# A change to a kernel

A Trainium2 kernel in raw Bass. Each change is traced through the code before it is run; then its result is given, and at the end why.

## The inputs

From the reference program:

~~~python
D_MODEL = 1024
BATCH = 1
SEQ = 256
DEPTH = 2
DEC_BATCH = 8
DEC_SEQ = 1
PAST_LEN = 256
PAGE_SIZE = 128
N_A_LAYERS = DEPTH // 2
N_B_LAYERS = DEPTH - N_A_LAYERS
N_DENSE = (DEPTH + 1) // 2
N_MOE = DEPTH // 2
GLA_HEADS = 4
GLA_KEY_DIM = D_MODEL // 2
GLA_VAL_DIM = D_MODEL
GLA_DK = GLA_KEY_DIM // GLA_HEADS
GLA_DV = GLA_VAL_DIM // GLA_HEADS
GLA_GATE_RANK = 16
GLA_GATE_NORM = 16.0
GLA_CHUNK = 64
GLA_IN_DIM = 2 * GLA_KEY_DIM + 2 * GLA_VAL_DIM + GLA_GATE_RANK
SB_HEADS = 16
SB_HEAD_DIM = D_MODEL // SB_HEADS
SB_QBLOCK = 128
SB_BIAS_INIT = -7.0
D_FF = 2816
N_EXPERTS = 8
TOP_K = 2
D_FF_EXPERT = 3584
EPS = 1e-6
kernel_name = "yoco_gla_stickbreaking_adaln_decoder_step"
~~~

The reference program's inputs, by name, type and shape:

~~~text
x_prompt: float32 [1, 256, 1024]
x_sample: float32 [8, 1, 1024]
cache_k: float32 [20, 128, 16, 64]
cache_v: float32 [20, 128, 16, 64]
state_gla: float32 [1, 8, 4, 128, 256]
page_table: int32 [8, 2]
c_prompt: float32 [1, 1024]
c_sample: float32 [8, 1024]
ada_w: float32 [2, 1024, 6144]
ada_b: float32 [2, 6144]
norm_mix: float32 [2, 1024]
norm_ffn: float32 [2, 1024]
gla_w_in: float32 [1, 1024, 3088]
gla_w_gate2: float32 [1, 16, 512]
gla_b_gate: float32 [1, 512]
gla_norm: float32 [1, 256]
gla_w_out: float32 [1, 1024, 1024]
kv_norm: float32 [1024]
kv_ada_w: float32 [1024, 2048]
kv_ada_b: float32 [2048]
kv_w: float32 [1024, 2048]
sb_w_q: float32 [1, 1024, 1024]
sb_b: float32 [1, 16]
sb_w_out: float32 [1, 1024, 1024]
ffn_w_gate_up: float32 [1, 1024, 5632]
ffn_w_down: float32 [1, 2816, 1024]
moe_w_router: float32 [1, 1024, 8]
moe_b_router: float32 [1, 8]
moe_w_gate_up: float32 [1, 8, 1024, 7168]
moe_w_down: float32 [1, 8, 3584, 1024]
final_norm: float32 [1024]
final_ada_w: float32 [1024, 2048]
final_ada_b: float32 [2048]
~~~

## The kernel

This version passes the check below. Parts that the changes do not touch are left out, as marked.

~~~python
from contextlib import ExitStack
import concourse.bass as bass
from concourse import mybir
ALU = mybir.AluOpType
ACT = mybir.ActivationFunctionType
AX = mybir.AxisListType
F32 = mybir.dt.float32
F32R = mybir.dt.float32r
U32 = mybir.dt.uint32
I32 = mybir.dt.int32
P = 128
D = 1024
KC = D // P
TP = 256
NB = 8
T = TP + NB
TT = 3
TOK = [P, P, NB]
NC9 = 1 + NB
STRIP = 32
STRIPS = P // STRIP
GH, DK, DV, C = 4, 128, 256, 64
NCH = TP // C
HALF = C // 2
GR = 16
SH, SD = 16, 64
PAGES = 2
FF, FE, NE = 2816, 3584, 8
FFC, FEC = FF // P, FE // P
DOWN_ROWS = -(-FFC // KC)
EPS = 1e-6
EXP_CAP = 43.0
S0 = 4
RING = 3
UNITS = 4
QUART = 1024
AHEAD = UNITS - 1
CAP = 128
TURN_ROWS_AT, SPLIT_ROWS_AT, GATE_ROWS_AT = 66, 70, 40
TILE = 4096
MIX0, FFN0, MIX1, KV, FFN1, FINAL = range(6)
IN_GLA, IN_GLA_OUT, IN_FFN, IN_Q, IN_KV, IN_SB_OUT = range(6)
IN_OF = {FFN0: IN_FFN, MIX1: IN_Q, KV: IN_KV}
SHORT, SHORT_IN = list(IN_OF), list(IN_OF.values())
LONG_NO = {MIX0: 0, FFN1: 1, FINAL: 2}
ROOT_NO = {MIX0: 0, FFN0: 1, MIX1: 2, FFN1: 3, FINAL: 4}
SHIFT = {MIX0: 0, FFN0: 24, KV: 96, MIX1: 48, FFN1: 72, FINAL: 112}
SCALE = {MIX0: 8, FFN0: 32, KV: 104, MIX1: 56, FFN1: 80, FINAL: 120}
GAIN = {MIX0: 0, FFN0: 16, KV: 32, MIX1: 8, FFN1: 24, FINAL: 40}
GATE = {MIX0: 16, FFN0: 40, MIX1: 64, FFN1: 88}
GLA_GAIN, GLA_BIAS, VEC_B = 48, 50, 54
ADA_ORDER = [*range(16), *range(24, 28), *range(16, 24), *range(28, 32)]
ADA_GROUPS = ((0, (0, 1)), (4, (2, 3)), (16, (4, 5)), (18, (4, 5)), (20, (6, 7)), (22, (6, 7)), (28, (2, 3)))
BEHIND_SUMS = {FFN0: 16, MIX1: 18, KV: 20}
ADA_STARTS = [start for start, _ in ADA_GROUPS]
ADA_BANKS = [[banks for start, banks in ADA_GROUPS if start <= i][-1][i % 2] for i in range(len(ADA_ORDER))]
ADA_NEEDED = {MIX0: 4, FFN0: 12, MIX1: 16, KV: 20, FFN1: 26, FINAL: 32}
STREAM = ([("ada", i) for i in range(4)] + [("gla_in", i) for i in range(6)] + [("ada", i) for i in range(4, 16)]
# ... lines 59 to 65 left out
TILE_AT = {k: n for n, k in enumerate(STREAM)}
STAYS = {("k_cache", 1): ("k_cache", 0), ("kv", 3): ("kv", 1)}
SLOT_AT, BEFORE = [], []
# ... lines 69 to 71 left out
BASE = SLOT_AT[-1] + 1
LAST_IN = [max(n for n, s in enumerate(SLOT_AT) if s == (BASE + j) % RING) for j in range(RING)]
PER_E = 21
WORK = 13 * 1024 + 96
WORK3 = WORK - 3 * P - SH
SPLIT = [t for t in STREAM if t[0] not in ("k_cache", "v_cache", "ada")]
UNIT_AT = {t: 4 * n for n, t in enumerate(SPLIT)}
LATE = [UNIT_AT[kind, 0] + m for kind in ("gla_in", "gla_out", "sb_out") for m in range(AHEAD)]
NU = 4 * len(SPLIT)
BLOCKS = ([("gla_in", i) for i in range(24)] + [("gla_out", i) for i in range(8)] + [("ffn_up", i) for i in range(44)]
          + [("ffn_down", i) for i in range(8)] + [("sb_q", i) for i in range(8)] + [("kv", i) for i in range(16)]
          + [("sb_out", i) for i in range(8)])
BLOCK_AT = {k: n for n, k in enumerate(BLOCKS)}
BY_ACT = ("gla_in", "kv", "sb_q")
NEVER = -1.0e30
Q_ROWS = 3
PAGES_DURING = {1: (0, 0), 2: (0, 1), 3: (1, 0), 4: (1, 1), 7: (0, 2), 8: (0, 3), 9: (1, 2), 10: (1, 3), 13: (0, 4),
                14: (0, 5), 15: (1, 4)}
PAGES_AFTER = ((1, 5), (0, 6), (0, 7), (1, 6), (1, 7))
ADA_DURING = {0: 22, 1: 23, 3: 24, 4: 25, 6: 26, 7: 27}
OWN_DURING = {2: 0, 3: 1, 5: 2, 6: 3}
TURNS = [(t, q) for q in range(4) for t in range(TT)]
TURN_AFTER = {5: 0, 6: 1, 7: 2, 9: 3, 10: 4, 11: 5, 13: 6, 14: 7, 15: 8}
def build(nc, A, O, cap=CAP):
    y_prompt, y_sample, k_prompt, v_prompt, gla_prompt, k_sample, v_sample, gla_sample = O
    ctx = ExitStack()
    with ctx:
        def sb(name, shape, dt=F32):
            return ctx.enter_context(nc.sbuf_tensor(name, shape, dt))
        def sem(name):
            return ctx.enter_context(nc.semaphore(name))
        ring = [sb(f"ring{i}", [P, TILE]) for i in range(RING)]
        x = sb("x", [P, KC, T])
        h = sb("h", [P, KC, T])
        w_hi = [sb(f"w_hi{i}", [P, QUART], F32R) for i in range(UNITS)]
        w_lo = [sb(f"w_lo{i}", [P, QUART], F32R) for i in range(UNITS)]
        mod = sb("mod", [P, P, NC9])
        gain = sb("gain", [P, 6, KC, NC9])
        vec_a = sb("vec_a", [P, P])
        vec_b = sb("vec_b", [P, VEC_B])
        rstd = sb("rstd", [P, T])
        ea = sb("ea", [P, GH, NB])
        top_i = sb("top_i", [P, TT, 8], U32)
        most = sb("most", [P, 1], I32)
        w_router = sb("w_router", [P, KC, NE])
        sb_bias = sb("sb_bias", [P, SH])
        router_bias = sb("router_bias", [P, NE])
        ident = sb("ident", [P, P])
        ones = sb("ones", [P, P])
        neg_after = sb("neg_after", [P, P])
        before = sb("before", [P, P])
        neg_ones = sb("neg_ones", [P, P])
        upto = sb("upto", [P, C])
        tiny = sb("tiny", [P, 1])
        of_sample = sb("of_sample", [P, NB])
        iota = sb("iota", [P, P])
        tmp8 = sb("tmp8", [P, KC, NB])
        c_pad = sb("c_pad", [P, KC, STRIP])
        ada_row = sb("ada_row", [P, 2, 512])
        psum = ctx.enter_context(nc.psum_tensor("psum", [P, 8 * 512], F32))
        pb = [psum[:, i * 512:(i + 1) * 512] for i in range(8)]
        stages = ctx.enter_context(ExitStack())
        def st_sb(stage, name, shape, dt=F32):
            return stage.enter_context(nc.sbuf_tensor(name, shape, dt))
        hh = st_sb(stages, "hh", [P, KC, T], F32R)
        hl = st_sb(stages, "hl", [P, KC, T], F32R)
        stage = ExitStack()
        big = st_sb(stage, "big", [P, 24, T])
        work = st_sb(stage, "work", [P, WORK])
        stage.close()
        def piece(at, shape, work=work):
            n = 1
            for s in shape[1:]:
                n *= s
            v = work[0:shape[0], at:at + n]
            if len(shape) == 3:
                v = v.rearrange("p (a b) -> p a b", a=shape[1])
            if len(shape) == 4:
                v = v.rearrange("p (a b c) -> p a b c", a=shape[1], b=shape[2])
            return v, at + n
        crow, at = piece(0, [NC9, D])
        csilu, at = piece(at, [NC9, D])
        at = 0
        la, at = piece(at, [P, GH, T])
        q_pad, _ = piece(0, [P, GH, NB * STRIP])
        t_abs, _ = piece(at, [P, GH, T])
        ke, _ = piece(at, [P, GH, TP])
        at += GH * T
        s0 = [piece(at + i * GH * DV, [P, GH, DV])[0] for i in range(S0)]
        cum, at = piece(at, [P, 32, HALF])
        qd, at = piece(at, [P, 32, HALF])
        kd, at = piece(at, [P, 32, HALF])
        qo, at = piece(at, [P, 16, HALF])
        ko, at = piece(at, [P, 16, HALF])
        qe, at = piece(at, [P, GH, TP])
        dec, at = piece(at, [P, 16])
        w_gate2, _ = piece(at, [GR, GH * DK])
        wr, _ = piece(at + GH * DK, [P, KC, GR])
        at += GH * DK + KC * GR
        rT, at = piece(at, [GR, T])
        ktok, at = piece(at, [P, 2, GH * DK])
        st, at = piece(at, [P, 8, C])
        state = []
        for i in range(2):
            v, at = piece(at, [P, GH, DV])
            state.append(v)
        k_rows, at = piece(at, [P, NB, DK])
        restart, _ = piece(at, [P, TP])
        rows_kv, at = piece(at, [P, 3 * P])
        ss_o, at = piece(at, [P, 2 * GH + 1])
        assert at <= WORK, at
        o_s, _ = piece(at - (2 * GH + 1) - 3 * P - NB * DK, [P, DV])
        flat = lambda v: v.rearrange("p a b -> p (a b)")
        state += [flat(big[:, 0:8, :])[:, i * GH * DV:(i + 1) * GH * DV].rearrange("p (g v) -> p g v", g=GH) for i in range(2)]
        o_tok = flat(big[:, 8:16, :])[:, 0:2 * D].rearrange("p (t d) -> p t d", t=2)
        vtok = flat(h[:])[:, 0:2 * D].rearrange("p (t d) -> p t d", t=2)
        xtok = big[:, :, :].rearrange("p a b -> p (a b)")[:, 0:TT * D].rearrange("p (t d) -> p t d", t=TT)
        stage = ExitStack()
        act_hi = st_sb(stage, "act_hi", [P, FFC, T], F32R)
        act_lo = st_sb(stage, "act_lo", [P, FFC, T], F32R)
        silu_a = st_sb(stage, "silu_a", [P, 2, T])
        act32 = st_sb(stage, "act32", [P, 2, T])
        zero_rows = st_sb(stage, "zero_rows", [P, D])
        stage.close()
        stage = ExitStack()
        kvq = st_sb(stage, "kvq", [P, 24, T])
        work3 = st_sb(stage, "work3", [P, WORK3])
        kvtok, at = piece(0, [P, TT, 2 * D], work3)
        q_row, at = piece(at, [P, D], work3)
        q_rows = [h[:].rearrange("p k t -> p (k t)")[:, i * D:(i + 1) * D] for i in range(2)] + [q_row]
        p_buf, at = piece(at, [P, 2, 2, 384], work3)
        l_buf, at = piece(at, [P, 2, 2, 384], work3)
        zs, at = piece(at, [P, PAGES, NB, STRIP], work3)
        ls, at = piece(at, [P, PAGES, NB, SH], work3)
        own_v, at = piece(at, [P, 8, SD], work3)
        qs_tok, at = piece(at, [NB, D], work3)
        own, at = piece(at, [P, 8], work3)
        sel_own, at = piece(at, [P, STRIPS], work3)
        rows_s = pb[4][:, TP:TP + KC * NB].rearrange("p (k b) -> p k b", b=NB)
        assert at <= WORK3, at
        never = st_sb(stage, "never", [P, P], F32R)
        ident_r = st_sb(stage, "ident_r", [P, P], F32R)
        sixty_fourth = st_sb(stage, "sixty_fourth", [P, P], F32R)
        bias_r = st_sb(stage, "bias_r", [P, SH], F32R)
        stage.close()
        q_scratch = nc.dram_tensor("q_scratch", [NB, D], F32)[:]
        routed = nc.dram_tensor("routed", [NE * T, D], F32)[:]
        expert_out = nc.dram_tensor("expert_out", [NE * CAP, D], F32)[:]
        expert_gated = nc.dram_tensor("expert_gated", [NE * CAP, D], F32)[:]
        last_rows = nc.dram_tensor("last_rows", [3, D], F32)[:]
        stages.close()
        stage = ExitStack()
        gate_tok = st_sb(stage, "gate_tok", [P, TT, NE])
        chosen = st_sb(stage, "chosen", [P, TT, NE])
        pos = st_sb(stage, "pos", [P, TT, NE])
        logit = st_sb(stage, "logit", [P, TT, NE])
        top = st_sb(stage, "top", [P, TT, 8])
        hit = st_sb(stage, "hit", [P, TT, NE])
        top_f = st_sb(stage, "top_f", [P, TT, 8])
        e2 = st_sb(stage, "e2", [P, 8])
        w1 = st_sb(stage, "w1", [P, 8])
        w2 = st_sb(stage, "w2", [P, 8])
        hit2 = st_sb(stage, "hit2", [P, TT, NE])
        slot_f = st_sb(stage, "slot_f", [P, TT, NE])
        slot_of_hit = st_sb(stage, "slot_of_hit", [P, 2, TT, NE])
        slot_sum = st_sb(stage, "slot_sum", [P, 2 * TT])
        row_of = st_sb(stage, "row_of", [P, 2 * TT], U32)
        row_back = st_sb(stage, "row_back", [P, 2 * TT], U32)
        lg8 = st_sb(stage, "lg8", [NE, T])
        h_tok = st_sb(stage, "h_tok", [P, TT, D])
        gathered = ExitStack()
        x_tok = st_sb(gathered, "x_tok", [P, 2, D])
        row_bc = st_sb(gathered, "row_bc", [P, 3, D])
        xe_rows = st_sb(gathered, "xe_rows", [CAP, D])
        xe_hi = st_sb(gathered, "xe_hi", [P, KC, CAP], F32R)
        xe_lo = st_sb(gathered, "xe_lo", [P, KC, CAP], F32R)
        at_hi = st_sb(gathered, "at_hi", [P, FEC, CAP], F32R)
        at_lo = st_sb(gathered, "at_lo", [P, FEC, CAP], F32R)
        silu_e = st_sb(gathered, "silu_e", [CAP, 512])
        act_e = st_sb(gathered, "act_e", [CAP, 512])
        y_e = st_sb(gathered, "y_e", [CAP, D])
        y_g = st_sb(gathered, "y_g", [CAP, D])
        gate_s = st_sb(gathered, "gate_s", [NB, 2, NB])
        square_sum = st_sb(gathered, "square_sum", [P, 2])
        squares_s = st_sb(gathered, "squares_s", [P, NB])
        gathered.close()
        last_kept = y_g[0:KC, 0:3 * P]
        back = [ring[0][:, t * 2 * D:(t + 1) * 2 * D].rearrange("p (c d) -> p c d", c=2) for t in range(2)]
        back.append(ring[1][:, 0:2 * D].rearrange("p (c d) -> p c d", c=2))
        gate_bc = st_sb(stage, "gate_bc", [P, NE, T])
        gateT = st_sb(stage, "gateT", [NE, T])
        silu_m = st_sb(stage, "silu_m", [P, 2, T])
        gated = st_sb(stage, "gated", [P, 2, T])
        act_m = st_sb(stage, "act_m", [P, FEC, T])
        stage.close()
        stage = ExitStack()
        ytok = st_sb(stage, "ytok", [P, TT, D])
        stage.close()
        def sel(b):
            return ident[0:NB, b:b + 1].to_broadcast([NB, P])
        S = {}
        def named(*names):
            for n in names:
                S[n] = sem(n)
        named("consts", "c_zero", "small_loaded", "c_loaded", "x_loaded", "vec_turned", "vec_kept",
              "c_silu", "c_turned", "c_kept",
              "x_turned", "x_kept", "hi_ready", "lo_ready", "unit_used", "ada_done", "ada_copied", "ada_turned",
              "ada_kept", "gains_ready", "squared", "ss_done", "ms_ready", "root_ready", "scaled", "h_ready", "hs_ready",
              "hh_ready", "hsh_ready", "hsl_ready", "hl_ready", "kept_act", "kept_dve", "silu_done", "act_step", "dve_step",
              "r_done", "r_kept", "out_gates", "gate_done", "log_sig", "args_ready", "exps_ready", "decayed",
              "scores_done", "scores_kept",
              "v_turned", "v_kept", "o_done", "o_scaled", "o_root", "o_rstd", "u_done", "state_ready", "kvs_turned", "kvs_kept", "k_rows_ready",
              "q_pad_ready", "outer_done", "o_turned", "o_gated", "o_hi", "os_scaled", "os_turned",
              "s_updated", *(f"s0_{what}{i}" for i in range(S0) for what in ("loaded", "stored")),
              "os_done", "state_stored", "act_ready", "act_hi_ready", "kv_turned",
              "kv_kept", "kv_stored", "qs_turned", "qs_kept", "q_stored", *(f"q_row{i}_loaded" for i in range(Q_ROWS)),
              "att_consts", "bias_ready", "z_s_ready",
              "prod0_ready", "prod1_ready", "z_done", "soft_ready",
              "l_ready", "rc_done", "p_exp", "pv_done", "abs_s", "soft_s", "l_s", "rcs_done", "args_s",
              "exps_s", "opv_done", "own_ready", "os_done_all", "os_hi", "os_lo", "logits_done",
              "gates_exp", "gates_exp_done", "gates_ready", "count_done", "most_ready", "h_tok_turned", "h_tok_kept",
              "lg_kept", "lg_turned", "routed_zero", "rows_placed", "rows_sent", "expert_rows",
              "last_sent", "last_spread", "y_e_sent", "y_back0", "y_back1", "y_back2",
              "xe_turned", "xe_hi_ready",
              "xe_lo_ready", "gate_up_kept", "e_silu", "turned", "at_hi_ready", "at_lo_ready", "y_e_kept",
              "down_part", "gateT_done", "gateT_kept", "gbc_done", "gbc_kept", "gate_half_done",
              "pair_done", "pair_silu", "pair_kept", "gated_ready", "down_done", "down_kept", "experts_done",
              "y_turned", "y_kept", "y_stored")
        for general, sparse in (("gateT_done", "once_turned"),
                             ("gateT_kept", "once_kept"),
                             ("gbc_done", "last_gains"),
                             ("gbc_kept", "y_kept_free"),
                             ("gate_half_done", "y_g_kept"),
                             ("pair_done", "x_final"),
                             ("pair_silu", "root_final"),
                             ("pair_kept", "y_final"),
                             ("gated_ready", "back_turned"),
                             ("down_done", "ss_s"),
                             ("down_kept", "sum_s"),
                             ("experts_done", "hs_final"),
                             ("y_turned", "root_s"),
                             ("y_kept", "hs_turned")):
            S[sparse] = S[general]
        loaded = [sem(f"ring_loaded{i}") for i in range(RING)]
        lands, count = [], [0] * RING
        for n, (kind, i) in enumerate(STREAM):
            count[SLOT_AT[n]] += 64 if kind in ("k_cache", "v_cache") else 32 if kind == "ffn_up" else 16
            lands.append(count[SLOT_AT[n]])
        LAND0 = list(count)
        def read_out(kind, i):
            if kind == "k_cache":
                return S["z_s_ready"], 2 * i + 2
            if kind == "v_cache":
                return S["opv_done"], STRIPS * (i + 1)
            if kind == "ada":
                return S["ada_done"], STRIPS * (i + 1)
            return S["lo_ready"], UNIT_AT[kind, i] + 4
        def quarter(raw, kind, j, ks=4):
            if kind == "up":
                return raw[:].rearrange("p (k c) -> p k c", c=512)[:, 2 * j:2 * j + 2, :]
            if kind == "down":
                return raw[:, j * D:(j + 1) * D].unsqueeze(1)
            if kind == "ffn_up":
                return raw[:].rearrange("p (k s c) -> p k s c", k=KC, s=2)[:, :, j % 2, j // 2 * P:(j // 2 + 1) * P]
            if kind == "ffn_down":
                return raw[:].rearrange("p (k c) -> p k c", k=KC)[:, 0:ks, j * P:(j + 1) * P]
            return raw[:].rearrange("p (k c) -> p k c", k=KC)[:, :, j * P:(j + 1) * P]
        def unit(v, kind, n, ks=4):
            k, c = {"up": (2, 512), "down": (1, D), "ffn_down": (ks, P)}.get(kind, (KC, P))
            return v[n % UNITS][:, 0:k * c].rearrange("p (k c) -> p k c", k=k)
        def chunks_of(kind, i):
            return min(KC, FFC - KC * (i % DOWN_ROWS)) if kind == "ffn_down" else 4
        empt, a_n, d_n = [], 0, 0
        for kind, i in BLOCKS:
            if kind in BY_ACT:
                a_n += 1
                empt.append(("kept_act", a_n))
            elif kind == "ffn_up":
                d_n += i % 2
                empt.append(("kept_dve", d_n + 1 - i % 2))
            else:
                d_n += 1
                empt.append(("kept_dve", d_n))
        block = ctx.enter_context(nc.Block())
        def slot(kind, i):
            return ring[SLOT_AT[TILE_AT[kind, i]]]
        def landed(eng, kind, i):
            n = TILE_AT[kind, i]
            eng.wait_ge(loaded[SLOT_AT[n]], lands[n])
        def expert_landed(eng, it, j):
            n = (BASE + j) % RING
            eng.wait_ge(loaded[n], it * (PER_E // RING * 16) + (LAND0[n] + 16 * (j // RING + 1)))
        def cols8(tile, n=512):
            return tile[:, 0:KC * n].rearrange("p (k c) -> p k c", k=KC)
        def rows(w, lo, n, c0=0, c1=D):
            return w[lo:lo + n * P, c0:c1].rearrange("(k p) c -> p k c", p=P)
        @block.sync
        def _(eng):
            eng.dma_start(crow[0:1, :], A["c_prompt"]).then_inc(S["c_loaded"], 16)
            eng.dma_start(crow[1:NC9, :], A["c_sample"]).then_inc(S["c_loaded"], 16)
            pages = {}
            for n, (kind, i) in enumerate(STREAM):
                dst, landing = ring[SLOT_AT[n]], loaded[SLOT_AT[n]]
                if kind == "ada" and 4 <= i < 4 + NB * PAGES:
                    b, page = (i - 4) // PAGES, (i - 4) % PAGES
                    pages[b, page] = eng.value_load(A["page_table"][b:b + 1, page:page + 1], min_val=0,
                                                    max_val=A["cache_k"].shape[0] - 1)
                if BEFORE[n] is not None:
                    eng.wait_ge(*read_out(*STREAM[BEFORE[n]]))
                if kind in ("k_cache", "v_cache"):
                    cache = A["cache_k" if kind == "k_cache" else "cache_v"].rearrange("n s h d -> n s (h d)")
                    for j in range(4):
                        b, page = 2 * i + j // 2, j % 2
                        eng.dma_start(dst[:, j * D:(j + 1) * D], cache[pages[b, page]]).then_inc(landing, 16)
                    continue
                c = i * 512
                if kind == "ada":
                    o = ADA_ORDER[i]
                    w, c = ((A["ada_w"][o // 12], (o % 12) * 512) if o < 24 else
                            (A["kv_ada_w"], (o - 24) * 512) if o < 28 else (A["final_ada_w"], (o - 28) * 512))
                    eng.dma_start(cols8(dst), rows(w, 0, KC, c, c + 512)).then_inc(landing, 16)
                elif kind == "ffn_up":
                    w = A["ffn_w_gate_up"][0].rearrange("(k p) (s c) -> p k s c", p=P, s=2)[:, :, :, i * 256:(i + 1) * 256]
                    d4 = dst[:].rearrange("p (k s c) -> p k s c", k=KC, s=2)
                    for s in range(2):
                        eng.dma_start(d4[:, :, s, :], w[:, :, s, :]).then_inc(landing, 16)
                elif kind == "ffn_down":
                    half, r = i // DOWN_ROWS, i % DOWN_ROWS
                    k = chunks_of(kind, i)
                    eng.dma_start(cols8(dst)[:, 0:k, :], rows(A["ffn_w_down"][0], r * D, k, half * 512,
                                                              half * 512 + 512)).then_inc(landing, 16)
                else:
                    w = {"gla_in": A["gla_w_in"][0], "gla_out": A["gla_w_out"][0], "kv": A["kv_w"],
                         "sb_q": A["sb_w_q"][0], "sb_out": A["sb_w_out"][0]}[kind]
                    eng.dma_start(cols8(dst), rows(w, 0, KC, c, c + 512)).then_inc(landing, 16)
            up, down = A["moe_w_gate_up"][0], A["moe_w_down"][0]
            def load(j, it):
                e, i = j // PER_E, j % PER_E
                dst = ring[(BASE + j) % RING]
                expert = it + e
                if i < 14:
                    c = (i % 2) * FE + (i // 2) * 512
                    src, to = up[expert, :, c:c + 512].rearrange("(k p) c -> p k c", p=P), cols8(dst)
                else:
                    lo = (i - 14) * 512
                    src = down[expert, lo:lo + 512, :].rearrange("(k p) c -> p k c", p=P)
                    to = dst[:].rearrange("p (k c) -> p k c", k=4)
                return to, src
            for j in range(RING):
                eng.wait_ge(*read_out(*STREAM[LAST_IN[j]]))
                to, src = load(j, 0)
                eng.dma_start(to, src).then_inc(loaded[(BASE + j) % RING], 16)
            with eng.Fori(0, NE - 1) as it:
                for j in range(RING, PER_E + RING):
                    to, src = load(j, it)
                    value = eng.snap(it * (4 * PER_E) + (NU + 4 * (j - RING) + 4))
                    eng.wait_ge(S["lo_ready"], value)
                    eng.dma_start(to, src).then_inc(loaded[(BASE + j) % RING], 16)
            for j in range(RING, PER_E):
                to, src = load(j, NE - 1)
                eng.wait_ge(S["lo_ready"], (NE - 1) * 4 * PER_E + NU + 4 * (j - RING) + 4)
                eng.dma_start(to, src).then_inc(loaded[(BASE + j) % RING], 16)
        @block.gpsimd
        def _(eng):
            eng.memset(ones[:], 1.0).then_inc(S["consts"], 1)
            eng.memset(ident[:], 0.0).then_inc(S["consts"], 1)
            eng.memset(neg_ones[:], -1.0).then_inc(S["consts"], 1)
            eng.wait_ge(S["consts"], 3)
            eng.affine_select(out=ident[:], in_=ident[:], compare_op=ALU.not_equal, fill=1.0, base=0,
                              pattern=[[-1, P]], channel_multiplier=1).then_inc(S["consts"], 1)
            eng.affine_select(out=neg_after[:], in_=neg_ones[:], compare_op=ALU.is_ge, fill=0.0, base=0,
                              pattern=[[-1, P]], channel_multiplier=1).then_inc(S["consts"], 1)
            eng.affine_select(out=before[:], in_=ones[:], compare_op=ALU.is_gt, fill=0.0, base=0,
                              pattern=[[1, P]], channel_multiplier=-1).then_inc(S["consts"], 1)
            for lo in (0, C):
                eng.wait_ge(S["consts"], 6 + lo // C)
# ... lines 448 to 516 left out
            def load_q(b):
                if b >= Q_ROWS:
                    eng.wait_ge(S["prod0_ready"], b - Q_ROWS + 1)
                    eng.wait_ge(S["prod1_ready"], b - Q_ROWS + 1)
                eng.dma_start(q_rows[b % Q_ROWS], q_scratch[b].partition_broadcast(P)).then_inc(S[f"q_row{b % Q_ROWS}_loaded"], 16)
# ... lines 522 to 531 left out
            eng.wait_ge(S["kv_kept"], 12)
            for t, outs in ((0, (k_prompt, v_prompt)), (1, (k_prompt, v_prompt)), (2, (k_sample, v_sample))):
                for s, o in enumerate(outs):
                    flat = o.rearrange("b s h d -> (b s) (h d)")
                    lo = t * P if t < 2 else 0
                    eng.dma_start(flat[lo:lo + TOK[t], :],
                                  kvtok[0:TOK[t], t, s * D:(s + 1) * D]).then_inc(S["kv_stored"], 16)
            def row_index(rows, t, c):
                return bass.IndirectOffsetOnAxis(rows[0:TOK[t], c * TT + t:c * TT + t + 1], 0)
            def expert_rows(e):
                eng.dma_start(xe_rows[:], routed[e * T:e * T + CAP, :]).then_inc(S["expert_rows"], 16)
# ... lines 543 to 548 left out
            busiest = eng.value_load(most[0:1, 0:1], min_val=0, max_val=T)
            with eng.If(busiest > cap):
                for t in range(TT):
                    eng.wait_ge(S["y_kept"], 2 * t + 2)
# ... lines 553 to 584 left out
        def _(eng):
# ... lines 586 to 598 left out
            def has_unit(n):
                eng.wait_ge(S["lo_ready"], n + 1)
            def ada_turn(i):
                eng.wait_ge(S["ada_copied"], i + 1)
                for j in range(4):
                    last = eng.transpose(pb[ADA_BANKS[i]][:, j * P:(j + 1) * P], ada_row[:, i % 2, j * P:(j + 1) * P], ident[:])
                last.then_inc(S["ada_turned"], 1)
# ... lines 606 to 631 left out
            def sum_squares(m):
                for k in range(KC):
                    eng.wait_ge(S["squared"], ROOT_NO[m] * KC + k + 1)
                    last = eng.matmul(pb[7][:, 0:T], ones[:], h[:, k, :], start=k == 0, stop=k == KC - 1)
                last.then_inc(S["ss_done"], 1)
            def free_bank(n):
                if n >= 4:
                    who, value = empt[n - 4]
                    eng.wait_ge(S[who], value)
            def three(to, wh, wl, ah, al, start, stop):
                eng.matmul(to, wh, ah, start=start, stop=False)
                eng.matmul(to, wh, al, start=False, stop=False)
                return eng.matmul(to, wl, ah, start=False, stop=stop)
# ... lines 645 to 661 left out
            def h_is_ready(m):
                eng.wait_ge(S["h_ready"], LONG_NO[m] * KC + KC)
                eng.wait_ge(S["hs_ready"], m + 1)
# ... lines 665 to 696 left out
            def turn_kv_s():
                eng.wait_ge(S["scores_kept"], 1)
                for g in range(GH):
                    to = pb[7][g * STRIP:(g + 1) * STRIP, :]
                    eng.matmul(to[:, 0:P], big[:, GH + g, T - STRIP:T], ident[:], start=True, stop=True)
                    for a in range(2):
                        last = eng.matmul(to[:, (a + 1) * P:(a + 2) * P], big[:, 8 + 2 * g + a, T - STRIP:T], ident[:], start=True, stop=True)
                last.then_inc(S["kvs_turned"], 1)
# ... lines 705 to 752 left out
            def turn_o(t):
                eng.wait_ge(S["o_scaled"], 2)
                if t == 1:
                    eng.wait_ge(S["o_gated"], 2)
                for k in range(KC):
                    last = eng.transpose(pb[6 + k % 2][:, k // 2 * P:(k // 2 + 1) * P], o_tok[:, t, k * P:(k + 1) * P], ident[:])
                last.then_inc(S["o_turned"], 1)
            AFTER_IN = {17: (turn_v, 0), 18: (scores_o,), 20: (turn_v, 1), 21: (turn_kv_s,), 22: (updates, 0), 23: (updates, 1)}
# ... lines 761 to 824 left out
            def behind_kv(i):
                if i == 0:
                    ada_turn(21)
                if i in TURN_AFTER:
                    if TURN_AFTER[i] == 0:
                        eng.wait_ge(S["ada_kept"], 22)
                    turn_kv(TURN_AFTER[i])
# ... lines 832 to 884 left out
            def own_rows(i, done):
                eng.wait_ge(S["own_ready"], i + 1)
                eng.wait_ge(S["hl_ready"], IN_SB_OUT * KC + done)
                for j in range(4):
                    last = eng.matmul(rows_s.rearrange("p (a j) b -> p a j b", a=2)[:, :, j, 2 * i:2 * i + 2],
                                      own_v.rearrange("p h d -> p (h d)")[:, j * P:(j + 1) * P],
                                      sel_own.rearrange("p (a o) -> p a o", a=2), start=True, stop=True, skip_group_check=True)
                last.then_inc(S["os_done_all"], 1)
# ... lines 893 to 895 left out
            G = SH // 2
# ... lines 897 to 927 left out
            def turn_h(i):
                t, a = i // 2, i % 2
                if i >= 2:
                    eng.wait_ge(S["h_tok_kept"], i - 1)
                for j in range(4):
                    last = eng.transpose(pb[6 + i % 2][0:TOK[t], j * P:(j + 1) * P], h[:, 4 * a + j, t * P:t * P + TOK[t]], ident[:])
                last.then_inc(S["h_tok_turned"], 1)
# ... lines 935 to 960 left out
            busiest = eng.value_load(most[0:1, 0:1], min_val=0, max_val=T)
            with eng.If(busiest > cap):
                for t in range(TT):
                    n = TOK[t]
# ... lines 965 to 1023 left out
                def turn_rows(done):
                    for a in range(2):
                        for k in range(4):
                            last = eng.transpose(pb[7 - 3 * a][:, k * CAP:(k + 1) * CAP], xe_rows[:, (4 * a + k) * P:(4 * a + k + 1) * P],
                                                 ident[:])
                        last.then_inc(S["xe_turned"], 1)
                def turn(p):
                    for j in range(4):
                        last = eng.transpose(pb[4 if p % 2 == 0 else 7][:, j * CAP:(j + 1) * CAP], act_e[:, j * P:(j + 1) * P],
                                             ident[:])
                    last.then_inc(S["turned"], 1)
# ... lines 1035 to 1087 left out
        def _(eng):
            steps = [0]
            def link(ins):
                steps[0] += 1
                ins.then_inc(S["act_step"], 1)
                eng.wait_ge(S["act_step"], steps[0])
            def split(m, late=False):
# ... lines 1095 to 1111 left out
            def ada_copy(i):
                eng.wait_ge(S["ada_done"], STRIPS * (i + 1))
                if i >= 2:
                    eng.wait_ge(S["ada_turned"], i - 1)
                eng.copy(ada_row[:, i % 2, :], pb[ADA_BANKS[i]]).then_inc(S["ada_copied"], 1)
            def first_splits(kind):
                for m in range(AHEAD):
                    split(UNIT_AT[kind, 0] + m, late=True)
            def ada(lo, hi, ends=False):
                for u in range(lo, hi):
                    i, j = u // 4, u % 4
                    if j == 0 and i not in ADA_STARTS:
                        ada_copy(i - 1)
                if ends:
                    ada_copy(hi // 4 - 1)
# ... lines 1127 to 1163 left out
            def block(kind, i):
                u = UNIT_AT[kind, i // 4] + i % 4
                split(u + AHEAD)
                eng.wait_ge(S["unit_used"], u + 1)
                return pb[BLOCK_AT[kind, i] % 4][:, 0:T]
            def split_during(kind, n_tiles, first=0):
                for u in range(4 * first, 4 * n_tiles):
                    split(UNIT_AT[kind, 0] + u + AHEAD)
# ... lines 1172 to 1190 left out
            def keep_v(t):
                eng.wait_ge(S["v_turned"], t + 1)
                eng.copy(vtok[:, t, 0:512], pb[4])
                eng.copy(vtok[:, t, 512:D], pb[5])
                eng.copy(ktok[:, t, :], pb[6]).then_inc(S["v_kept"], 1)
            for i in range(24):
# ... lines 1197 to 1203 left out
                if i < 4:
                    ins = eng.activation(big[:, i, :], got, ACT.Copy, scale=float(DK) ** -0.5)
                else:
                    ins = eng.copy(big[:, i, :], got)
                ins.then_inc(S["kept_act"], 1)
                if i in (18, 21):
                    keep_v(i // 20)
# ... lines 1211 to 1273 left out
            def keep_kv(i):
                t, q = TURNS[i]
                eng.wait_ge(S["kv_turned"], i + 1)
                eng.copy(kvtok[0:TOK[t], t, q * 512:(q + 1) * 512], pb[6 + i % 2][0:TOK[t], :]).then_inc(S["kv_kept"], 1)
# ... lines 1278 to 1285 left out
            def soft(g):
                eng.wait_ge(S["z_done"], g + 1)
                if g >= 2:
                    eng.wait_ge(S["rc_done"], g - 1)
                lg = l_buf[:, g % 2, :, :]
                link(eng.activation(lg, z_banks(g), ACT.Abs))
                link(eng.activation(lg, lg, ACT.Exp, scale=-1.0))
                eng.activation(lg, lg, ACT.Ln, bias=1.0).then_inc(S["soft_ready"], 1)
            G = SH // 2
# ... lines 1295 to 1332 left out
            busiest = eng.value_load(most[0:1, 0:1], min_val=0, max_val=T)
            with eng.If(busiest > cap):
                eng.wait_ge(S["gateT_done"], 1)
                eng.copy(gateT[:], pb[4][0:NE, 0:T]).then_inc(S["gateT_kept"], 1)
# ... lines 1337 to 1358 left out
                def keep_gathered(done):
                    for a in range(2):
                        eng.wait_ge(S["xe_turned"], done + (a + 1))
                        eng.copy(xe_hi[:, 4 * a:4 * a + 4, :],
                                 pb[7 - 3 * a].rearrange("p (k c) -> p k c", k=4)).then_inc(S["xe_hi_ready"], 1)
# ... lines 1364 to 1392 left out
                def root_of(t):
                    eng.wait_ge(S["x_final"], t + 1)
                    link(eng.activation(back[t][:, 0, :], x_tok[:, t, :], ACT.Square, accum_out=square_sum[:, t:t + 1]))
                    eng.activation(square_sum[:, t:t + 1], square_sum[:, t:t + 1], ACT.Sqrt, bias=tiny[:],
                                   scale=1.0 / D).then_inc(S["root_final"], 1)
                def put_out(t):
                    eng.wait_ge(S["y_final"], t + 1)
                    eng.dma_start(y_prompt[0, t * P:(t + 1) * P, :], x_tok[:, t, :]).then_inc(S["y_stored"], 16)
# ... lines 1401 to 1410 left out
        def _(eng):
            steps = [0]
            def link(ins):
                steps[0] += 1
                ins.then_inc(S["dve_step"], 1)
                eng.wait_ge(S["dve_step"], steps[0])
            def split(m, late=False):
                if m >= NU or m in LATE and not late:
                    return
                kind, i = SPLIT[m // 4]
                ks = chunks_of(kind, i)
                eng.wait_ge(S["hi_ready"], m + 1)
                eng.tensor_tensor(unit(w_lo, kind, m, ks), quarter(slot(kind, i), kind, m % 4, ks),
                                  unit(w_hi, kind, m, ks), ALU.subtract).then_inc(S["lo_ready"], 1)
            def first_splits(kind):
                for m in range(AHEAD):
                    split(UNIT_AT[kind, 0] + m, late=True)
# ... lines 1428 to 1431 left out
            def ada_add(i):
                o = ADA_ORDER[i]
                eng.wait_ge(S["ada_turned"], i + 1)
                to, got = mod[:, 4 * o:4 * o + 4, :], pb[ADA_BANKS[i]].rearrange("p (k g c) -> p k c g", k=4, c=STRIP)
                link(eng.tensor_reduce(to, got[:, :, 0:NC9, :], AX.X, ALU.add))
                eng.tensor_tensor(to, to, vec_a[:, 4 * o:4 * o + 4].unsqueeze(2).to_broadcast([P, 4, NC9]),
                                  ALU.add).then_inc(S["ada_kept"], 1)
            def ada(lo, hi, ends=False):
                for u in range(lo, hi):
                    i, j = u // 4, u % 4
                    if j == 3 and i not in ADA_STARTS:
                        ada_add(i - 1)
                if ends:
                    ada_add(hi // 4 - 1)
# ... lines 1446 to 1486 left out
            def low_parts(m):
                for k in range(KC):
                    eng.wait_ge(S["hh_ready"], m * KC + k + 1)
                    eng.tensor_tensor(hl[:, k, :], h[:, k, :], hh[:, k, :], ALU.subtract).then_inc(S["hl_ready"], 1)
            def split_during(kind, n_tiles, first=0):
                for u in range(4 * first, 4 * n_tiles):
                    split(UNIT_AT[kind, 0] + u + AHEAD)
            def add_to_x(got, k, gate, parted, value):
                xs, ts = x[:, k, TP:T], tmp8[:, k, :]
                eng.scalar_tensor_tensor(x[:, k, 0:TP], got[:, 0:TP], mod[:, gate + k, 0:1], x[:, k, 0:TP], ALU.mult, ALU.add)
                eng.tensor_tensor(ts, got[:, TP:T], mod[:, gate + k, 1:NC9], ALU.mult).then_inc(parted, 1)
                eng.wait_ge(parted, value)
                return eng.tensor_tensor(xs, xs, ts, ALU.add)
# ... lines 1500 to 1576 left out
            def update_s(b):
                eng.wait_ge(S[f"s0_loaded{b % S0}"], 16 * (b // S0 + 1))
                eng.wait_ge(S["outer_done"], STRIPS * (b + 1))
                s = s0[b % S0]
                for g in range(GH):
                    last = eng.scalar_tensor_tensor(s[:, g, :], s[:, g, :], ea[:, g, b:b + 1], pb[g % 2][:, g // 2 * DV:(g // 2 + 1) * DV],
                                                    ALU.mult, ALU.add)
                last.then_inc(S["s_updated"], 1)
# ... lines 1585 to 1592 left out
            def low_o(t):
                eng.wait_ge(S["o_hi"], t + 1)
                by_half = lambda v: v[:, :, t * P:(t + 1) * P]
                eng.tensor_tensor(by_half(hl), by_half(h), by_half(hh), ALU.subtract)
            def roots(n, lo, hi):
                eng.wait_ge(S["o_root"], n + 1)
                eng.reciprocal(ss_o[:, lo:hi], ss_o[:, lo:hi]).then_inc(S["o_rstd"], 1)
# ... lines 1600 to 1671 left out
            def page0_scores(b):
                if b % 2 == 0:
                    landed(eng, "k_cache", b // 2)
                eng.wait_ge(S[f"q_row{b % Q_ROWS}_loaded"], 16 * (b // Q_ROWS + 1))
                eng.tensor_tensor(page_of(b, 0), page_of(b, 0), q_rows[b % Q_ROWS], ALU.mult).then_inc(S["prod0_ready"], 1)
                eng.wait_ge(S["prod0_ready"], b + 1)
                eng.tensor_reduce(zs[:, 0, b, 0:SH], by_head(page_of(b, 0)), AX.X, ALU.add)
            def page1_scores(b):
                eng.wait_ge(S["prod1_ready"], b + 1)
                eng.tensor_reduce(zs[:, 1, b, 0:SH], by_head(page_of(b, 1)), AX.X, ALU.add).then_inc(S["z_s_ready"], 1)
# ... lines 1682 to 1690 left out
            G = SH // 2
            z_banks = lambda g: psum[:, 2 * (g % 2) * 512:(2 * (g % 2) + 2) * 512].rearrange("p (a c) -> p a c", a=2)[:, :, 0:384]
            def softplus(g):
                eng.wait_ge(S["soft_ready"], g + 1)
                lg = l_buf[:, g % 2, :, :]
                eng.scalar_tensor_tensor(lg, z_banks(g), 0.0, lg, ALU.max, ALU.add).then_inc(S["l_ready"], 1)
# ... lines 1697 to 1699 left out
            def own_values(i):
                eng.wait_ge(S["opv_done"], STRIPS * (i + 1))
                if i >= 1:
                    eng.wait_ge(S["os_done_all"], i)
                eng.tensor_tensor(own_v, pb[5].rearrange("p (h d) -> p h d", h=8),
                                  own.unsqueeze(2).to_broadcast([P, 8, SD]), ALU.mult).then_inc(S["own_ready"], 1)
# ... lines 1706 to 1714 left out
                if g == 0:
                    eng.wait_ge(S["z_s_ready"], NB)
                    link(eng.tensor_tensor(as_rows(z_of_s), as_rows(z_of_s), sb_bias[:].unsqueeze(1).to_broadcast([P, PAGES * NB, SH]),
                                           ALU.add))
                    eng.scalar_tensor_tensor(as_rows(ls), as_rows(z_of_s), -1.0, as_rows(z_of_s), ALU.mult, ALU.max).then_inc(S["abs_s"], 1)
                if g == 1:
                    eng.wait_ge(S["soft_s"], 1)
                    eng.scalar_tensor_tensor(as_rows(ls), as_rows(z_of_s), 0.0, as_rows(ls), ALU.max, ALU.add).then_inc(S["l_s"], 1)
                if g == 2:
                    eng.wait_ge(S["rcs_done"], 1)
                    eng.tensor_tensor(as_rows(z_of_s), as_rows(z_of_s), pb[5][:, 0:256].rearrange("p (r h) -> p r h", h=SH),
                                      ALU.add).then_inc(S["args_s"], 1)
                if g in OWN_DURING:
                    own_values(OWN_DURING[g])
            eng.wait_ge(S["os_hi"], 1)
            eng.tensor_tensor(hl[:, :, TP:T], rows_s, hh[:, :, TP:T], ALU.subtract).then_inc(S["os_lo"], 1)
            first_splits("sb_out")
            for i in range(8):
                add_block("sb_out", i, GATE[MIX1])
            ada(112, 116)
            norm(FFN1)
            eng.wait_ge(S["kv_stored"], 16 * 6)
            eng.memset(slot_f[:], 0.0)
            link(eng.memset(logit[:], 0.0))
            eng.wait_ge(S["lg_turned"], 1)
            for t in range(TT):
                n = TOK[t]
                last = eng.tensor_tensor(logit[0:n, t, :], pb[5][0:n, t * NE:(t + 1) * NE], router_bias[0:n, :], ALU.add)
            link(last)
            for t in range(TT):
                last = eng.max(top[:, t, :], logit[:, t, :])
            link(last)
            eng.tensor_tensor(e2[:, 0:TT], top[:, :, 1], top[:, :, 0], ALU.subtract).then_inc(S["gates_exp"], 1)
            for t in range(TT):
                last = eng.max_index(top_i[:, t, :], top[:, t, :], logit[:, t, :])
            link(last)
            link(eng.tensor_copy(top_f[:], top_i[:]))
            per_expert = lambda v: v.unsqueeze(2).to_broadcast([P, TT, NE])
            experts = iota[:, 0:NE].unsqueeze(1).to_broadcast([P, TT, NE])
            eng.tensor_tensor(hit[:], experts, per_expert(top_f[:, :, 0]), ALU.is_equal)
            link(eng.tensor_tensor(hit2[:], experts, per_expert(top_f[:, :, 1]), ALU.is_equal))
            eng.tensor_tensor(chosen[:], hit2[:], hit[:], ALU.add).then_inc(S["gates_ready"], 1)
            eng.wait_ge(S["gates_exp_done"], 1)
            link(eng.tensor_scalar(w1[:, 0:TT], e2[:, 0:TT], 1.0, None, ALU.add))
            link(eng.reciprocal(w1[:, 0:TT], w1[:, 0:TT]))
            link(eng.tensor_tensor(w2[:, 0:TT], e2[:, 0:TT], w1[:, 0:TT], ALU.mult))
            eng.wait_ge(S["gates_ready"], 1)
            eng.wait_ge(S["count_done"], 1)
            for t in range(TT):
                n = TOK[t]
                last = eng.scalar_tensor_tensor(slot_f[0:n, t, :], iota[0:n, 0:NE], float(T), pb[5][0:n, t * NE:(t + 1) * NE],
                                                ALU.mult, ALU.add)
            link(last)
            eng.tensor_tensor(slot_of_hit[:, 0, :, :], slot_f[:], hit[:], ALU.mult)
            link(eng.tensor_tensor(slot_of_hit[:, 1, :, :], slot_f[:], hit2[:], ALU.mult))
            link(eng.tensor_reduce(slot_sum[:], slot_of_hit[:].rearrange("p c t e -> p (c t) e"), AX.X, ALU.add))
            eng.tensor_copy(row_of[:], slot_sum[:]).then_inc(S["rows_placed"], 1)
            link(eng.tensor_reduce(w1[:, 7:8], pb[5][:, TT * NE:(TT + 1) * NE], AX.X, ALU.max))
            eng.tensor_copy(most[:], w1[:, 7:8]).then_inc(S["most_ready"], 1)
            eng.wait_ge(S["most_ready"], 1)
            eng.tensor_tensor(gate_tok[:], hit[:], per_expert(w1[:, 0:TT]), ALU.mult)
            link(eng.tensor_tensor(slot_of_hit[:, 0, :, :], hit2[:], per_expert(w2[:, 0:TT]), ALU.mult))
            eng.tensor_tensor(gate_tok[:], gate_tok[:], slot_of_hit[:, 0, :, :], ALU.add)
            link(eng.scalar_tensor_tensor(slot_f[:], experts, float(CAP - T), slot_f[:], ALU.mult, ALU.add))
            eng.tensor_tensor(slot_of_hit[:, 0, :, :], slot_f[:], hit[:], ALU.mult)
            link(eng.tensor_tensor(slot_of_hit[:, 1, :, :], slot_f[:], hit2[:], ALU.mult))
            link(eng.tensor_reduce(slot_sum[:], slot_of_hit[:].rearrange("p c t e -> p (c t) e"), AX.X, ALU.add))
            eng.tensor_copy(row_back[:], slot_sum[:])
            ada(116, 128, ends=True)
            busiest = eng.value_load(most[0:1, 0:1], min_val=0, max_val=T)
            with eng.If(busiest > cap):
                eng.nop().then_inc(S["down_kept"], 1)
                eng.wait_ge(S["gbc_kept"], NE)
                with eng.Fori(0, NE) as it:
                    for n in range(FEC):
                        eng.wait_ge(S["pair_done"], it * FEC + (n + 1))
                        eng.tensor_tensor(gated[:, n % 2, :], pb[2 * (n % 2) + 1][:, 0:T], gate_bc[:, it, :],
                                          ALU.mult).then_inc(S["gated_ready"], 1)
                        eng.wait_ge(S["gated_ready"], it * FEC + (n + 1))
                        eng.wait_ge(S["pair_silu"], it * FEC + (n + 1))
                        eng.tensor_tensor(act_m[:, n, :], silu_m[:, n % 2, :], gated[:, n % 2, :],
                                          ALU.mult).then_inc(S["pair_kept"], 1)
                        if n % 4 == 3:
                            eng.nop().then_inc(S["lo_ready"], 4)
                            eng.nop().then_inc(S["lo_ready"], 4)
                    for n in range(56):
                        eng.wait_ge(S["down_done"], it * 56 + (n + 1))
                        eng.wait_ge(S["down_kept"], it * 56 + (n + 1))
                        add_to_x(pb[n % 4], n % 8, GATE[FFN1], S["down_part"], it * 56 + (n + 1)).then_inc(S["down_kept"], 1)
                        if n % 8 == 7:
                            eng.nop().then_inc(S["lo_ready"], 4)
                eng.wait_ge(S["down_kept"], NE * 56 + 1)
                eng.nop().then_inc(S["experts_done"], 1)
                branched = steps[0]
                norm(FINAL)
            with eng.Else():
                steps[0] = branched
                eng.memset(pb[5], 0.0)
                eng.memset(pb[6], 0.0).then_inc(S["y_kept_free"], 2)
                eng.wait_ge(S["ada_kept"], ADA_NEEDED[FINAL])
                for c, w in enumerate((w1, w2)):
                    eng.tensor_scalar(gate_s[:, c, :], ident[0:NB, 0:NB], w[0:NB, 2:3], None, ALU.mult)
                eng.scalar_tensor_tensor(gain[:, FINAL, :, :], mod[:, SCALE[FINAL]:SCALE[FINAL] + KC, :], 1.0,
                                         vec_b[:, GAIN[FINAL]:GAIN[FINAL] + KC].unsqueeze(2).to_broadcast([P, KC, NC9]),
                                         ALU.add, ALU.mult).then_inc(S["last_gains"], 1)
                def keep_gathered(done):
                    for a in range(2):
                        eng.wait_ge(S["xe_hi_ready"], done + (a + 1))
                        eng.tensor_tensor(xe_lo[:, 4 * a:4 * a + 4, :], pb[7 - 3 * a].rearrange("p (k c) -> p k c", k=4),
                                          xe_hi[:, 4 * a:4 * a + 4, :], ALU.subtract).then_inc(S["xe_lo_ready"], 1)
                def gate_rows(lo, hi):
                    return eng.tensor_tensor(y_g[:, lo:hi], y_e[:, lo:hi], row_bc[:, 0, lo:hi], ALU.mult)
                keep_gathered(0)
                with eng.Fori(0, NE) as it:
                    for j in range(4 * PER_E):
                        n = NU + j
                        kind = "up" if j < 56 else "down"
                        eng.wait_ge(S["hi_ready"], it * (4 * PER_E) + (n + 1))
                        eng.tensor_tensor(unit(w_lo, kind, n), quarter(ring[(BASE + j // 4) % RING], kind, j % 4),
                                          unit(w_hi, kind, n), ALU.subtract).then_inc(S["lo_ready"], 1)
                        if j % 8 == 3 and 11 <= j <= 59:
                            p = (j - 11) // 8
                            eng.wait_ge(S["unit_used"], it * (4 * PER_E) + (NU + 8 * p + 8))
                            eng.wait_ge(S["e_silu"], it * 7 + (p + 1))
                            if p >= 1:
                                eng.wait_ge(S["turned"], it * 7 + p)
                            eng.tensor_tensor(act_e[:], silu_e[:], pb[2 * (p % 2) + 1], ALU.mult).then_inc(S["gate_up_kept"], 1)
                        if j % 8 == 7 and 15 <= j <= 63:
                            p = (j - 15) // 8
                            eng.wait_ge(S["at_hi_ready"], it * 7 + (p + 1))
                            eng.tensor_tensor(at_lo[:, 4 * p:4 * p + 4, :],
                                              pb[4 if p % 2 == 0 else 7].rearrange("p (k c) -> p k c", k=4),
                                              at_hi[:, 4 * p:4 * p + 4, :], ALU.subtract).then_inc(S["at_lo_ready"], 1)
                        if j == SPLIT_ROWS_AT:
                            keep_gathered(it * 2 + 2)
                        if j == GATE_ROWS_AT:
                            eng.wait_ge(S["last_spread"], 48)
                            eng.wait_ge(S["y_e_kept"], it + 1)
                            gate_rows(0, D).then_inc(S["y_g_kept"], 1)
                eng.wait_ge(S["y_e_kept"], NE + 1)
                gate_rows(0, D).then_inc(S["y_g_kept"], 1)
                for t in range(2):
                    eng.wait_ge(S[f"y_back{t}"], 32)
                    link(eng.scalar_tensor_tensor(x_tok[:, t, :], back[t][:, 0, :], w1[:, t:t + 1], x_tok[:, t, :], ALU.mult, ALU.add))
                    eng.scalar_tensor_tensor(x_tok[:, t, :], back[t][:, 1, :], w2[:, t:t + 1], x_tok[:, t, :],
                                             ALU.mult, ALU.add).then_inc(S["x_final"], 1)
                xs, hs = x[:, :, TP:T], h[:, :, TP:T]
                eng.wait_ge(S["back_turned"], 1)
                got = pb[4][:, 0:KC * NB].rearrange("p (k b) -> p k b", b=NB)
                link(eng.tensor_tensor(tmp8[:], got, mod[:, GATE[FFN1]:GATE[FFN1] + KC, 1:NC9], ALU.mult))
                link(eng.tensor_tensor(xs, xs, tmp8[:], ALU.add))
                link(eng.tensor_tensor(tmp8[:], xs, xs, ALU.mult))
                eng.tensor_reduce(squares_s[:], tmp8[:].rearrange("p k b -> p b k"), AX.X, ALU.add).then_inc(S["ss_s"], 1)
                def finish(t):
                    eng.wait_ge(S["root_final"], t + 1)
                    link(eng.reciprocal(square_sum[:, t:t + 1], square_sum[:, t:t + 1]))
                    link(eng.scalar_tensor_tensor(x_tok[:, t, :], x_tok[:, t, :], square_sum[:, t:t + 1], row_bc[:, 1, :],
                                                  ALU.mult, ALU.mult))
                    eng.tensor_tensor(x_tok[:, t, :], x_tok[:, t, :], row_bc[:, 2, :], ALU.add).then_inc(S["y_final"], 1)
                finish(0)
                eng.wait_ge(S["root_s"], 1)
                link(eng.reciprocal(squares_s[:], squares_s[:]))
                link(eng.tensor_tensor(hs, xs, squares_s[:].unsqueeze(1).to_broadcast([P, KC, NB]), ALU.mult))
                link(eng.tensor_tensor(hs, hs, gain[:, FINAL, :, 1:NC9], ALU.mult))
                eng.tensor_tensor(hs, hs, mod[:, SHIFT[FINAL]:SHIFT[FINAL] + KC, 1:NC9], ALU.add).then_inc(S["hs_final"], 1)
                finish(1)
_OUTS = [(1, TP, D), (NB, 1, D), (1, TP, SH, SD), (1, TP, SH, SD), (1, 1, GH, DK, DV), (NB, 1, SH, SD), (NB, 1, SH, SD),
         (1, NB, GH, DK, DV)]
def kernel(**inputs):
    import numpy as _np
    import concourse.bacc as _bacc
    from concourse import mybir as _mybir
    from concourse.bass_utils import run_bass_kernel_spmd as _run
    nc = _bacc.Bacc("TRN2", target_bir_lowering=False, num_devices=1)
    arrays, ins = {}, {}
    for name in inputs:
        a = _np.ascontiguousarray(inputs[name])
        arrays[f"in_{name}"] = a
        ins[name] = nc.dram_tensor(f"in_{name}", a.shape, _mybir.dt.from_np(a.dtype), kind="ExternalInput").ap()
    outs = [nc.dram_tensor(f"out_{i}", s, F32, kind="ExternalOutput").ap() for i, s in enumerate(_OUTS)]
    build(nc, ins, outs)
    r = _run(nc, [arrays], core_ids=[0])
    return tuple(r.results[0][f"out_{i}"] for i in range(len(_OUTS)))
~~~

## The check

Each version is built for the chip and then run in the instruction-level simulator with its race detector on. The run must end, and the outputs must be finite and agree with the reference within bounds. A version can fail by a data race, a semaphore race, a deadlock, NaN or inf, wrong values, a read of memory that it has not written, or a refusal by the build. The simulator fills memory that was never written with NaN and refuses most reads of bytes that still belong to an earlier tile.

## Change 1, to the kernel above

~~~diff
--- before.py
+++ after.py
@@ -263,8 +263,6 @@
         silu_m = st_sb(stage, "silu_m", [P, 2, T])
         gated = st_sb(stage, "gated", [P, 2, T])
         act_m = st_sb(stage, "act_m", [P, FEC, T])
-        stage.close()
-        stage = ExitStack()
         ytok = st_sb(stage, "ytok", [P, TT, D])
         stage.close()
         def sel(b):
@@ -1892,6 +1890,6 @@
         arrays[f"in_{name}"] = a
         ins[name] = nc.dram_tensor(f"in_{name}", a.shape, _mybir.dt.from_np(a.dtype), kind="ExternalInput").ap()
     outs = [nc.dram_tensor(f"out_{i}", s, F32, kind="ExternalOutput").ap() for i, s in enumerate(_OUTS)]
-    build(nc, ins, outs)
+    build(nc, ins, outs, cap=64)
     r = _run(nc, [arrays], core_ids=[0])
     return tuple(r.results[0][f"out_{i}"] for i in range(len(_OUTS)))
~~~

### Trace

1. The diff in order.
 - Hunk 1 removes `stage.close()` and `stage = ExitStack()` before `ytok`. `ytok` [P, 3, 1024] moves from the start of the MoE stage to behind `act_m`.
 - Hunk 2 passes `cap=64` to `build`. This touches `eng.If(busiest > cap)` on the engines that branch. `CAP` stays 128, so shapes, `row_back` and the DRAM tensors keep their sizes.

2. Which branch runs? T = 264 tokens with two experts each give 528 choices over 8 experts, a mean of 66. The busiest expert therefore has at least 66 rows, and 66 > 64. Every branching engine loads the same `most[0:1, 0:1]`, so all take the `If` arm. `CAP` buffers and `row_back` matter only in `Else`.

3. Does the larger stage fit? The permanent tensors sum to 116256 bytes per partition: rings 49152, `x` and `h` 16896, weights 32768, the rest 17440. `gate_tok` to `h_tok` add 14568. `gate_bc` 8448, `gateT` 1056, `silu_m` and `gated` 4224 and `act_m` 29568 make 43296. `ytok` adds 12288. The end is about 186408. The `big`/`work` stage with `hh`/`hl` already reaches about 212128, so the peak does not move.

4. Whose bytes does `ytok` now share? It occupies about 174120 to 186408. The `gathered` stack starts at about 130824; offsets 43296 to 55584 fall in `at_hi` (32768 to 47104) and `at_lo` (47104 to 61440). Both are touched only in `Else` in the printed lines, so that overlap is between exclusive arms.

5. Does it meet attention data? `work3` starts at about 158496, so `ytok` covers about its bytes 15624 to 27912: the tail of `kvtok` (to 24576) and part of `q_row`. The `kvtok` stores are counted by `kv_stored`, and VectorE executes `eng.wait_ge(S["kv_stored"], 16 * 6)` before routing. `q_row` readers increment `prod0_ready` and `prod1_ready`, consumed before `z_s_ready` reaches NB. The output turn comes after routing, all experts and `norm(FINAL)`. Ordered.

6. What did the old place share? Stage bytes 0 to 12288: the gates, `lg8` and most of `h_tok`. `h_tok` feeds row DMAs, whose completion in this arm is not printed. The move takes `ytok` off those bytes.

7. Do the ring counts close in the newly taken arm? For `it`=0, n=3 gives two increments of 4, reaching NU+8. Sync's j=3 load needs NU+4 and j=4 needs NU+8. Tiles 0, 1 and 2 are already loaded, so n=0..3 can use tiles 0 and 1. Seven such pairs give 56. Down n=7, 15, ..., 55 give 7*4 = 28. The total is 84 = 4*PER_E. At `it`=7 the base is 7*84, the value sync uses in its final loop. No cycle.

8. Can a nop signal early? The Trainium skill's PSUM page warns that an increment on a nop is no completion signal for earlier engine work. Here the freed bytes are ring weights read by TensorE, and VectorE waited for `pair_done` or `down_done` before each nop. The `experts_done` nop follows a wait for `down_kept` at NE*56+1 = 449, whose 448 real increments sit on the additions. Closed by those waits.

9. Do the VectorE products and sums order? `gated` is read after `gated_ready` it*28+n+1. `act_m` also waits for `pair_silu`. Down n=0 requires `down_kept` 1, supplied by the opening nop; n=1 requires 2, from the first addition; n=55 at `it`=7 requires 448. Chunk 0 is updated again at n=8 after `down_kept` 9, so the earlier sum on `x` has landed. `down_part` climbs one per n, matching its wait.

10. Are the step counters consistent? The `If` arm uses no `link` before `branched = steps[0]`; `Else` resets to it. Only the taken arm counts at run time.

11. Aliased names such as `down_kept`/`sum_s` and `y_kept`/`hs_turned` are used by one arm each in the printed lines. The y stores wait for `y_kept` 2, 4 and 6, the same protocol at either address.

12. What is left out: the general-arm bodies of TensorE, ScalarE and GpSimd, `norm`, and whether any `gathered` buffer is filled before the branch. `x_tok` and `row_bc` would meet `gate_bc`, `gateT`, `silu_m`, `gated` and the start of `act_m`; `xe_rows` would meet `act_m`. No printed line places such a DMA ahead of the branch.

13. Forecast: the diff sends the run through the dense expert arm and gives its output buffer private bytes within that arm. The riskiest new access is the write of `ytok` over old `kvtok` bytes, closed by the `kv_stored` wait at 96. Counts of the dense arm close where printed; the remaining risk sits in its unseen lines. A pass is likelier.

Verdict before the run: it passes the check (chance of passing: 73 in 100).

### Result

The version passed the check.

## Why change 1 passed

A near version failed with a data race:

~~~text
RaceCondition: Single-core race (core 0)
WRITE(ytok) without proper synchronization with prior op READ(row_of) that updates rows_sent to 16, but this WRITE only waited on rows_sent >= 0.
Prior Instruction I-891 :  PL DMACopy out=[dt.float32@routed_set:[[1024, 2112], [1, 1024]]] in=[dt.float32@h_tok_set:[[3072, 128], [1, 1024]], dt.uint32@row_of_set:[[6, 128], [1, 1]], R[Pool_last_index_889]] queue=qPoolDynamic mode=Copy oob_is_err=True cce_op=AluOpType.bypass single_packet=False ant_dge_precooked=False  update:S[rows_sent]+=16
[cut]
~~~

From that version to this one:

~~~diff
--- before.py
+++ after.py
@@ -264,6 +264,4 @@
         gated = st_sb(stage, "gated", [P, 2, T])
         act_m = st_sb(stage, "act_m", [P, FEC, T])
-        stage.close()
-        stage = ExitStack()
         ytok = st_sb(stage, "ytok", [P, TT, D])
         stage.close()
~~~

With `cap=64` the general arm must run: 264 tokens with two experts each make 528 choices, so the busiest of 8 experts has at least 66. The easiest place to break was the writing of `ytok`. In the near version `stage.close()` and `stage = ExitStack()` put `ytok` at the base of the MoE stage, over 12288 bytes that start with `gate_tok`. `row_of` lies there, near stage byte 1200, and so do about 10,000 bytes of `h_tok`.

The message names that overlap: Pool DMA I-891 reads `h_tok` and `row_of` and adds 16 to `rows_sent`, while the `ytok` write had only waited for `rows_sent >= 0`. The checker's rule, from the message, is that an engine's write over bytes that a DMA reads must be ordered after that DMA's completion. The DMA skill page gives the same basis: only the full increment shows that the transfer has ended.

Here `ytok = st_sb(stage, "ytok", [P, TT, D])` follows `act_m` in the same open stage. It starts about 57,900 bytes above the base, at about 174120, clear of both DMA operands, so that wait is not needed for `ytok`. The new place lies over old `kvtok` bytes, whose stores VectorE awaits with `eng.wait_ge(S["kv_stored"], 16 * 6)`.

The trace in hindsight. The forecast was right. Step 6 decided it: it saw that the old place covered the gates, `lg8` and most of `h_tok`, and that the move takes `ytok` off them. It did not name `row_of` or `rows_sent`, and step 13 ranked `kvtok` as the riskiest overlap instead. Step 5 looked only at the attention data and left out the other earlier stages. In the dense feed-forward stage `ytok` also covers the end of `act_lo` (from about 174120 to 179616), all of `silu_a` and `act32` (about 179616 to 183840) and about the first 2,600 bytes of `zero_rows`, which spans about 183840 to 187936. In the first stage it covers part of `work`. The uses of the four feed-forward buffers are not printed, and the pass shows no fault there. Steps 11 and 12 rested partly on left-out arm bodies. The pass settles in the simulator the open doubts about those bodies, the `gathered` buffers and the dense arm's counts; it settles nothing about the chip.

To carry over. When a changed threshold forces a rarely taken arm, list which earlier buffers each of that arm's outputs overlays, and check that every DMA reading them, its index operand included, has its completion awaited before the first write.
